# A change to a kernel

A Trainium2 kernel in raw Bass. Each change is traced through the code before it is run; then its result is given, and at the end why.

## The inputs

From the reference program:

~~~python
D_MODEL = 1024
BATCH = 1
SEQ = 256
DEPTH = 1
DEC_BATCH = 8
DEC_SEQ = 8
PAST_LEN = 2048
PAGE_SIZE = 128
CHUNK = 128
A_GROUPS = 8
A_GROUP_DIM = D_MODEL // 8
A_WIDTH = A_GROUPS * A_GROUP_DIM
POOL_WINDOWS = (2, 4, 8, 16)
POOL_GROUPS = len(POOL_WINDOWS)
POOL_GROUP_DIM = D_MODEL // 8
POOL_WIDTH = POOL_GROUPS * POOL_GROUP_DIM
POOL_HIST = max(POOL_WINDOWS) - 1
MEM_LEN = 256
MEM_HEADS = 4
MEM_HEAD_DIM = D_MODEL // 8
MEM_WIDTH = MEM_HEADS * MEM_HEAD_DIM
N_BRANCHES = 3
OFF_P = 2 * A_WIDTH
OFF_Q = OFF_P + POOL_WIDTH
OFF_G = OFF_Q + MEM_WIDTH
C_IN = OFF_G + N_BRANCHES * D_MODEL
N_EXPERTS = 32
TOP_K = 4
D_FF = D_MODEL
SWIGLU_LIMIT = 7.0
SWIGLU_ALPHA = 1.702
EXPERT_BLOCK = 128
LN_EPS = 1e-5
DN_ALPHA = (2 * DEPTH) ** 0.25
DN_BETA = (8 * DEPTH) ** -0.25
kernel_name = 'gated_hybrid_chunkmlp_pool_memattn_moe'
~~~

The reference program's inputs, by name, type and shape:

~~~text
x_prompt: float32 [1, 256, 1024]
x_sample: float32 [8, 8, 1024]
state_pool: float32 [1, 8, 15, 512]
cache_mem_k: float32 [1, 8, 256, 4, 128]
cache_mem_v: float32 [1, 8, 256, 4, 128]
mem_prompt: float32 [1, 256, 1024]
w_in: float32 [1, 1024, 6144]
b_in: float32 [1, 6144]
ln_v_g: float32 [1, 1024]
ln_v_b: float32 [1, 1024]
w_s: float32 [1, 8, 128, 128]
b_s: float32 [1, 8, 128]
w_a_out: float32 [1, 1024, 1024]
w_pool: float32 [1, 4, 128, 128]
ls_pool: float32 [1, 512]
w_b_out: float32 [1, 512, 1024]
w_mk: float32 [1, 1024, 512]
w_mv: float32 [1, 1024, 512]
w_m_out: float32 [1, 512, 1024]
w_o: float32 [1, 1024, 1024]
ln1_g: float32 [1, 1024]
ln1_b: float32 [1, 1024]
w_r: float32 [1, 1024, 32]
b_r: float32 [1, 32]
w1: float32 [1, 32, 1024, 2048]
b1: float32 [1, 32, 2048]
w2: float32 [1, 32, 1024, 1024]
b2: float32 [1, 32, 1024]
ln2_g: float32 [1, 1024]
ln2_b: float32 [1, 1024]
~~~

## The kernel

This version passes the check below. Parts that the changes do not touch are left out, as marked.

~~~python
from contextlib import ExitStack
import concourse.bass as bass
from concourse import mybir
F32 = mybir.dt.float32
F32R = mybir.dt.float32r
BF16 = mybir.dt.bfloat16
I32 = mybir.dt.int32
ALU = mybir.AluOpType
ACT = mybir.ActivationFunctionType
AX = mybir.AxisListType
P = 128
D = 1024
KD = D // P
HALF = D // 2
SEQ, NB, LS = 256, 8, 8
T = SEQ + NB * LS
ROWS = [128, 128, 64]
# ... lines 18 to 21 left out
NE, TOPK = 32, 4
# ... lines 23 to 29 left out
RING = 12
HR = 6
SEG = HIST + LS
# ... lines 33 to 38 stand in the diff
    s += [(w, i) for w in ("kc", "vc") for i in range(4)]
    for i in range(4):
        s += [("gA", i), ("wa", i)]
# ... lines 42 to 45 left out
def head_tiles():
# ... lines 47 to 58 left out
        t += [("gA", 2 * i), ("gA", 2 * i + 1), ("wa", 2 * i), ("wa", 2 * i + 1)]
    t += [("yb", g) for g in range(PG)]
    for g, w in (("gB", "wb"), ("gM", "wm")):
# ... lines 62 to 69 stand in the diff
SPLITS = [key for key in SLOTS if key[0] not in ("mem", "kc", "vc")]
BIG = 2 * SLOT
BIGS = RING // 2
# ... lines 73 to 77 left out
def build(nc, a, o):
    ctx = ExitStack()
    with ctx:
        def sem(name):
            return ctx.enter_context(nc.semaphore(name))
# ... lines 83 to 88 left out
        def at(name, shape, off, dt=F32):
            return nc.alloc_sbuf_tensor_at(name, shape, dt, offset=off)
        def small(name, shape, dt=F32):
            n = 4
            for x in shape[1:]:
                n *= x
            return at(name, shape, region(n), dt)
# ... lines 96 to 121 left out
        x_lo = at("x_lo", [P, 3, D], rC, F32R)
        rD = region(10240)
        xT_hi = at("xT_hi", [P, KD, T], rD, F32R)
        x1T = at("x1T", [P, KD, T], rD)
# ... lines 126 to 138 left out
        x_hi = at("x_hi", [P, 3, D], rE, F32R)
# ... lines 140 to 155 left out
        rJ = region(10240)
        wsT = at("wsT", [P, GA, P], rJ)
        bd = at("bd", [NB * LS, GA, NB * LS], rJ + 4096)
        bsb = at("bsb", [P, GA, P], rJ + 6144)
        histr = at("histr", [NB * HIST, PG * P], rJ)
        PTs = at("PTs", [P, 2, NB, HEADS, LS], rJ + 7680)
        hT = at("hT", [P, KD, T], rJ)
# ... lines 163 to 168 stand in the diff
        uT = at("uT", [P, KD, T], rH)
        aT_lo = at("aT_lo", [P, KD, T], rH, F32R)
        b1x = at("b1x", [3 * NE, 2 * D], rH)
# ... lines 172 to 178 left out
        upper = small("upper", [P, P], BF16)
        ones = small("ones", [P, P], BF16)
        slotj = small("slotj", [P, CAP])
        slotj_i = at("slotj_i", [P, CAP], rJ, I32)
        bdmask = small("bdmask", [NB * LS, NB, LS])
        rep8 = small("rep8", [LS, NB, LS])
# ... lines 185 to 190 stand in the diff
        thr = small("thr", [1, PASSES - 1])
        rW = region(2048)
        wpool = at("wpool", [P, PG, P], rW)
        wr_g = at("wr_g", [P, KD, NE], rW)
        gb1 = small("gb1", [P, 2, KD])
# ... lines 196 to 208 left out
        lg = small("lg", [P, 3, NE])
        top8 = small("top8", [P, 3, 8])
        gt = at("gt", [P, 3, NE], rH)
        eq = at("eq", [P, 3, NE], rH + 384)
        ceq = at("ceq", [P, 3, NE], rH + 768)
        mask = small("mask", [P, 3, NE], BF16)
        nsel = small("nsel", [P, 3])
        ge = at("ge", [P, 3, NE], rH + 1152)
# ... lines 217 to 222 left out
        ps = ctx.enter_context(nc.psum_tensor("ps", [P, 8, 512], F32))
        slot_full = [sem(f"slot_full{i}") for i in range(HR)]
        big_full = [sem(f"big_full{i}") for i in range(BIGS)]
        spare_full = sem("spare_full")
        slot_free = sem("slot_free")
        bank_full = [sem(f"bank_full{i}") for i in range(8)]
        bank_free = [sem(f"bank_free{i}") for i in range(8)]
        x_in = [sem(f"x_in{tt}") for tt in range(3)]
        bias_in, vparam_in, const_in, ws_in, hist_in, ln_in, b1_in, b2_in = (sem(n) for n in (
            "bias_in", "vparam_in", "const_in", "ws_in", "hist_in", "ln_in", "b1_in", "b2_in"))
        cv_out, mkv_out, pout_out, hist_out, y_out = (sem(n) for n in (
            "cv_out", "mkv_out", "pout_out", "hist_out", "y_out"))
        consts, ops_pool, ops_dve = sem("consts"), sem("ops_pool"), sem("ops_dve")
# ... lines 236 to 242 stand in the diff
            "sm_max", "sm_done", "qmask_ready", "d_ready", "h_added"))
        norm2_ready = sem("norm2_ready")
        x1_left, x1_right, y_left, y_right, right_normal = (sem(n) for n in (
            "x1_left", "x1_right", "y_left", "y_right", "right_normal"))
        lg_ready, ge_ready, mask_ready, ebias_ready, npass_ready = (sem(n) for n in (
            "lg_ready", "ge_ready", "mask_ready", "ebias_ready", "npass_ready"))
        slots_moved, pick_ready, sel_ready, pickg_ready, pickT_turned, pickT_ready = (sem(n) for n in (
            "slots_moved", "pick_ready", "sel_ready", "pickg_ready", "pickT_turned", "pickT_ready"))
        x_halved, x_split, rows_done, rows_copied = (sem(n) for n in (
            "x_halved", "x_split", "rows_done", "rows_copied"))
        xg_done, xg_ready, up_done, gm_ready, lin_ready = (sem(n) for n in (
            "xg_done", "xg_ready", "up_done", "gm_ready", "lin_ready"))
        sg_ready, act_ready, act_turned, actT_ready = (sem(n) for n in (
            "sg_ready", "act_ready", "act_turned", "actT_ready"))
        last_done, last_added = sem("last_done"), sem("last_added")
        y_done, y_left_out, y_right_out, part_done, part_added = (sem(n) for n in (
            "y_done", "y_left_out", "y_right_out", "part_done", "part_added"))
        def bank(*key):
            return ps[:, TILES[key] % 8, :]
        def full(*key):
            return bank_full[TILES[key] % 8], TILES[key] // 8 + 1
        def fills(*key):
            return bank_full[TILES[key] % 8], 1
        def frees(*key):
            return bank_free[TILES[key] % 8], 1
        def copied(*key):
            return bank_free[TILES[key] % 8], TILES[key] // 8 + 1
# ... lines 270 to 308 left out
        GB, LB, XG, AT, YB, O0, ST = 0, 1, 2, 4, 5, 6, 7
        PAIRS = NE // 2
        LAST_PARTS = (4, 0, 1, 2, 3)
        LAST_BANKS = (AT, ST, YB, XG, O0)
        UP_PARTS = [(GB, 0), (GB, 1), (LB, 0), (LB, 1)]
        def norm_half(link, buf, tt, side, g, b):
            r, c = slice(0, ROWS[tt]), slice(HALF * side, HALF * side + HALF)
            v = buf[r, tt, c]
            link(nc.vector.scalar_tensor_tensor(out=v, in0=v, scalar=mv[r, tt, 0:1], in1=g[r, c],
                                                op0=ALU.subtract, op1=ALU.mult))
            return nc.vector.scalar_tensor_tensor(out=v, in0=v, scalar=rstd[r, tt:tt + 1], in1=b[r, c],
# ... lines 320 to 326 stand in the diff
            slots = list(SLOTS)
            for m in range(2):
                sp.dma_start(x[:, m, :], a["x_prompt"][P * m:P * m + P, :]).then_inc(x_in[m], 16)
            sp.dma_start(x[0:64, 2, :], a["x_sample"]).then_inc(x_in[2], 16)
            for n, key in enumerate(slots):
# ... lines 332 to 400 left out
            for h in range(2):
                sp.dma_start(o["y_s"][:, HALF * h:HALF * h + HALF], y2[64 * h:64 * h + 64, :]).then_inc(y_out, 16)
# ... lines 403 to 405 left out
            for h in range(2):
                sp.wait_ge(y_left, 3 + h)
                sp.dma_start(o["y_p"][P:2 * P, HALF * h:HALF * h + HALF],
                             yacc[:, 1, HALF * h:HALF * h + HALF]).then_inc(y_out, 16)
            sp.wait_ge(y_out, 80)
        @block.gpsimd
        def _(pool):
            n = [0]
            def link(ins):
                n[0] += 1
                ins.then_inc(ops_pool, 1)
                pool.wait_ge(ops_pool, n[0])
            def select(out, op, fill, base, pattern, mult):
                return pool.affine_select(out=out, in_=out, compare_op=op, fill=fill, base=base,
                                          pattern=pattern, channel_multiplier=mult)
            link(pool.memset(ident[:, :], 0.0))
            select(ident[:, :], ALU.not_equal, 1.0, 0, [[-1, P]], 1).then_inc(consts, 1)
            pool.memset(ones_f[:, :], 1.0).then_inc(consts, 1)
            link(pool.memset(upper_f[:, :], 1.0))
            select(upper_f[:, :], ALU.is_gt, 0.0, 0, [[1, P]], -1).then_inc(consts, 1)
            link(pool.memset(bdmask[:, :, :], 1.0))
            link(select(bdmask[:, :, :], ALU.is_ge, 0.0, 0, [[-LS, NB], [0, LS]], 1))
            select(bdmask[:, :, :], ALU.is_ge, 0.0, LS - 1, [[LS, NB], [0, LS]], -1).then_inc(consts, 1)
            link(pool.memset(rep8[:, :, :], 0.0))
            select(rep8[:, :, :], ALU.not_equal, 1.0, 0, [[0, NB], [-1, LS]], 1).then_inc(consts, 1)
# ... lines 431 to 438 left out
            pool.iota(slotj_i[:, :], [[1, CAP]], base=1, channel_multiplier=0).then_inc(consts, 1)
            pool.iota(pos_i[:, :], [[1, HIST + 1]], base=1, channel_multiplier=0).then_inc(consts, 1)
            for i in range(PASSES - 1):
# ... lines 442 to 447 stand in the diff
                    pool.wait_ge(w_high, SPLITS.index(key) + 1)
                    pool.tensor_tensor(ring_lo[:, SLOTS[key] % HR, :], slot(*key),
                                       w_hi[:, SPLITS.index(key) % 2, :].bitcast(F32), ALU.subtract)\
                        .then_inc(w_low, 1)
            at_v, at_mk, at_mv, at_q, at_gate, at_b = (
                SPLITS.index((w, 0)) for w in ("v", "mk", "mv", "q", "gA", "gB"))
            pool.wait_ge(w_high, 1)
            pool.tensor_tensor(channels(ring_lo[:, 0, :], 1), channels(ring[:, 0, :], 1),
                               channels(w_hi[:, 0, :], 1).bitcast(F32), ALU.subtract).then_inc(w_low, 1)
            lows(*SPLITS[at_v + 1:at_mk])
            pool.wait_ge(*copied("ws", 0))
            pool.wait_ge(*copied("ws", 1))
            select(wsT[:, :, :], ALU.is_ge, 0.0, 0, [[0, GA], [1, P]], -1).then_inc(wsT_ready, 1)
# ... lines 461 to 467 left out
            for m in range(2):
                pool.wait_ge(*copied("mv", m))
            pool.dma_start(o["mv"].rearrange("(m p) c -> p m c", m=2), mvp[:, :, :]).then_inc(mkv_out, 16)
            for m in range(2):
                pool.wait_ge(*copied("mkp", m))
            pool.dma_start(o["mk"].rearrange("(m p) c -> p m c", m=2), mkp[:, :, :]).then_inc(mkv_out, 16)
            lows(*SPLITS[at_gate:at_gate + 2])
            pool.wait_ge(*copied("pout", 0))
# ... lines 476 to 479 left out
            pool.memset(ones_l[:, :], 1.0).then_inc(ones_ready, 1)
            for i, w in enumerate(("ln1_g", "ln1_b")):
                pool.dma_start(gb1[:, i, :].rearrange("p (j k) -> p j k", k=2),
                               a[w].rearrange("(j p k) -> p j k", p=P, k=2)).then_inc(gb1_in, 16)
# ... lines 484 to 493 left out
            def right_half(nth, buf, tt, g, b):
                r, c = slice(0, ROWS[tt]), slice(HALF, D)
# ... lines 496 to 505 stand in the diff
            pool.wait_ge(pout_out, 32)
            pool.wait_ge(hist_out, 16)
        @block.scalar
        def _(act):
# ... lines 510 to 513 left out
            def high(*key):
# ... lines 515 to 518 left out
                act.copy(w_hi[:, i % 2, :], slot(*key)).then_inc(w_high, 1)
            def high_after(*key):
                high(*SPLITS[SPLITS.index(key) + 2])
            for k in range(KD):
                act.wait_ge(*full("xT", k))
                act.copy(xT_hi[:, k, :], bank("xT", k)[:, 0:T]).then_inc(x_high, 1)
            act.wait_ge(w_high, 1)
            high("v", 1)
            def root(nth, tt):
                r = slice(0, ROWS[tt])
                act.wait_ge(var_ready, nth)
                act.activation(rstd[r, tt:tt + 1], rstd[r, tt:tt + 1], ACT.Sqrt).then_inc(std_ready, 1)
            def normal_right(nth, buf, tt, done):
                r = slice(0, ROWS[tt])
                act.wait_ge(rstd_ready, nth)
                act.activation(buf[r, tt, HALF:D], buf[r, tt, HALF:D], ACT.Identity, bias=shift[r, tt:tt + 1],
                               scale=rstd[r, tt:tt + 1]).then_inc(done, 1)
            act.wait_ge(*copied("bias", 0))
            for c in range(KD):
                act.wait_ge(*full("v", c))
                act.activation(vT[:, c, :], bank("v", c)[:, 0:T], ACT.Gelu_apprx_tanh,
                               bias=bT[:, BIAS["v"] + c:BIAS["v"] + c + 1]).then_inc(*frees("v", c))
                if c % 2:
                    high_after("v", c // 2)
            for c in range(KD):
                act.wait_ge(*full("u", c))
                act.activation(uT[:, c, :], bank("u", c)[:, 0:T], ACT.Gelu_apprx_tanh,
                               bias=bT[:, BIAS["u"] + c:BIAS["u"] + c + 1]).then_inc(*frees("u", c))
# ... lines 547 to 555 left out
            for i in range(2):
                act.wait_ge(*full("mk", i))
                act.copy(mkT[:, 2 * i:2 * i + 2, :], bank("mk", i).rearrange("p (h m) -> p h m", h=2))\
                    .then_inc(*frees("mk", i))
                high_after("mk", i)
            for g in range(GA):
                act.wait_ge(a_ready, g + 1)
                act.copy(aT_hi[:, g, :], uT[:, g, :]).then_inc(a_high, 1)
# ... lines 564 to 579 left out
            for h in range(HEADS):
# ... lines 581 to 585 left out
                ins.then_inc(*frees("sc", h))
            for hp in range(2):
                for b in range(1, NB, 2):
                    act.wait_ge(*full("kt", hp, b))
                    act.copy(kTs[:, b, :, :], bank("kt", hp, b).rearrange("p (h m) -> p h m", h=2))\
                        .then_inc(*frees("kt", hp, b))
                act.wait_ge(sm_max, HEADS + hp + 1)
                act.activation(Ps[:, hp, :], bank("ss", hp)[:, 0:MEM], ACT.Exp, bias=nmx[:, 8 + hp:9 + hp],
                               scale=SCALE, accum_out=ssum[:, 8 + hp:9 + hp]).then_inc(*frees("ss", hp))
            for kind, h in (("pt", 0), ("pt", 1), ("o", 0), ("pt", 2), ("o", 1), ("pt", 3), ("o", 2), ("o", 3)):
                act.wait_ge(*full(kind, h))
                if kind == "pt":
                    act.copy(PT[:, h % 2, :, :], bank("pt", h).rearrange("p (m l) -> p m l", m=2))\
                        .then_inc(*frees("pt", h))
                else:
                    act.copy(oT_hi[:, h, 0:SEQ], bank("o", h)[:, 0:SEQ]).then_inc(o_high, 1)
            act.wait_ge(*full("sv", 0))
            act.copy(sov[:, 0, :], bank("sv", 0)).then_inc(*frees("sv", 0))
            for i in range(2):
                high_after("p", i)
            def gate(kind, c, n):
# ... lines 607 to 609 left out
                act.activation(gbuf[:, n % 4, :], bank(kind, c)[:, 0:T], ACT.Sigmoid,
                               bias=bT[:, BIAS[kind] + c:BIAS[kind] + c + 1]).then_inc(*frees(kind, c))
# ... lines 612 to 620 left out
            for gk, wk, first in (("gB", "wb", KD), ("gM", "wm", 2 * KD)):
                for i in range(2):
# ... lines 623 to 626 left out
                    if wk == "wm":
                        for c in range(4 * i, 4 * i + 4):
                            act.wait_ge(h_added, KD + c + 1)
                            act.copy(hT_hi[:, c, :], hT[:, c, :]).then_inc(h_high, 1)
# ... lines 631 to 633 left out
            def halve(tt):
                r = slice(0, ROWS[tt])
                act.wait_ge(x1_left, TILE_ORDER.index(tt) + 1)
                act.wait_ge(x1_right, TILE_ORDER.index(tt) + 1)
                act.copy(x_hi[r, tt, :], x[r, tt, :]).then_inc(x_halved, 1)
            root(4, 2)
            normal_right(4, x, 2, x1_right)
# ... lines 641 to 654 stand in the diff
                act.copy(xrow[:, HALF * h:HALF * h + HALF], ps[:, XG + h, :]).then_inc(rows_copied, 1)
            def gathered(g, h):
                act.wait_ge(xg_done, 2 * g + h + 1)
                for k in range(4 * h, 4 * h + 4):
                    ins = act.activation(xg[:, k, :, :].rearrange("p e c -> p (e c)"),
                                         ps[:, XG + h, P * (k % 4):P * (k % 4) + P], ACT.Identity,
                                         bias=gb1[:, 1, k:k + 1], scale=gb1[:, 0, k:k + 1])
                ins.then_inc(xg_ready, 1)
            def pair(q, i):
                for par in range(2):
# ... lines 665 to 669 left out
                    act.activation(actT[:, :, :, :], ps[:, AT, :].rearrange("p (c h s) -> p c h s", c=4, h=2),
                                   ACT.Copy, scale=1.0 / SW_ALPHA).then_inc(actT_ready, 1)
                    if par == 1:
                        gathered(q * (PAIRS + 1) + i + 1, 0)
                    act.wait_ge(y_done, e + 1)
                    act.copy(ypair[CAP * par:CAP * par + CAP, 0:512], ps[0:CAP, YB, :]).then_inc(y_left_out, 1)
# ... lines 676 to 682 stand in the diff
            act.wait_ge(ln_in, 64)
            for i, to in enumerate((g2s, b2ln)):
                for h in range(2):
                    r = slice(64 * h, 64 * h + 64)
                    act.copy(to[r, :], ln2[r, i, HALF * h:HALF * h + HALF]).then_inc(norm2_ready, 1)
# ... lines 688 to 707 left out
        def _(dve):
            n = [0]
            def link(ins):
                n[0] += 1
                ins.then_inc(ops_dve, 1)
                dve.wait_ge(ops_dve, n[0])
            def moments(tt, parts, nth):
                r = slice(0, ROWS[tt])
                link(dve.bn_aggr(mv[r, tt, :], stats[r, tt, 0:parts, :].rearrange("p c s -> p (c s)")))
                dve.tensor_scalar(rstd[r, tt:tt + 1], mv[r, tt, 1:2], EPS, None, ALU.add).then_inc(var_ready, 1)
# ... lines 718 to 721 left out
            def inverse(tt, nth):
                r = slice(0, ROWS[tt])
                dve.wait_ge(std_ready, nth)
                link(dve.reciprocal(rstd[r, tt:tt + 1], rstd[r, tt:tt + 1]))
                dve.tensor_scalar(shift[r, tt:tt + 1], mv[r, tt, 0:1], rstd[r, tt:tt + 1], -1.0,
                                  ALU.mult, ALU.mult).then_inc(rstd_ready, 1)
            def x_lower(k):
                dve.wait_ge(*full("xT", k))
                dve.wait_ge(x_high, k + 1)
                dve.tensor_tensor(xT_lo[:, k, :], bank("xT", k)[:, 0:T], xT_hi[:, k, :].bitcast(F32), ALU.subtract)\
                   .then_inc(*frees("xT", k))
# ... lines 733 to 739 left out
            dve.tensor_tensor(channels(ring_lo[:, 0, :], 0), channels(ring[:, 0, :], 0),
                              channels(w_hi[:, 0, :], 0).bitcast(F32), ALU.subtract).then_inc(first_low, 1)
# ... lines 742 to 880 left out
            for i in range(2):
                dve.wait_ge(*full("so", i))
                cols = slice(SEQ + 32 * i, SEQ + 32 * i + 32)
# ... lines 884 to 924 left out
            for g in range(PG):
                dve.wait_ge(yb_high, g + 1)
                dve.scalar_tensor_tensor(out=ybT_lo[:, g, :], in0=bank("yb", g)[:, 0:T],
                                         scalar=bT[:, LS_COL + g:LS_COL + g + 1],
                                         in1=ybT_hi[:, g, :].bitcast(F32), op0=ALU.mult, op1=ALU.subtract)\
                   .then_inc(*frees("yb", g))
            dve.wait_ge(gb1_in, 32)
# ... lines 932 to 935 left out
            dve.tensor_reduce(wr_bs[:, :], wr_b[:, :, :].rearrange("p k e -> p e k"), AX.X, ALU.add)\
               .then_inc(wr_ready, 1)
# ... lines 938 to 946 left out
            for g, w in (("gB", "wb"), ("gM", "wm")):
# ... lines 948 to 950 left out
                for c in range(KD):
                    dve.wait_ge(*full(w, c))
                    dve.wait_ge(*copied(g, c))
                    dve.tensor_tensor(gbuf[:, c % 4, :], bank(w, c)[:, 0:T], gbuf[:, c % 4, :], ALU.mult)\
                       .then_inc(*frees(w, c))
                    dve.wait_ge(*copied(w, c))
                    dve.tensor_tensor(hT[:, c, :], hT[:, c, :], gbuf[:, c % 4, :], ALU.add).then_inc(h_added, 1)
# ... lines 958 to 962 left out
            dve.tensor_tensor(brb[:, :], bank("rb", 0)[:, 0:NE], brb[:, :], ALU.add).then_inc(*frees("rb", 0))
            for s, tt in TOKEN_ORDER:
# ... lines 965 to 967 left out
                cols = slice(256 * s, 256 * (s + n_slots))
                dve.scalar_tensor_tensor(out=x[r, tt, cols], in0=x[r, tt, cols], scalar=ALPHA,
                                         in1=out[r, 0:256 * n_slots], op0=ALU.mult, op1=ALU.add)\
                   .then_inc(*frees("wo", s, tt))
# ... lines 972 to 974 left out
                dve.wait_ge(*copied("wo", s, tt))
                for j in range(n_slots):
                    ins = dve.bn_stats(stats[r, tt, s + j, :], x[r, tt, 256 * (s + j):256 * (s + j + 1)])
                if s + n_slots == 4:
                    nth = TILE_ORDER.index(tt)
                    link(ins)
                    moments(tt, 4, 4 + nth)
                    inverse(tt, 4 + nth)
                    normal_left(tt).then_inc(x1_left, 1)
# ... lines 984 to 996 stand in the diff
                ins = dve.max(out=top8[:, tt, :], in_=lg[:, tt, :])
            link(ins)
            fourth = top8[:, :, TOPK - 1:TOPK].broadcast_to([P, 3, NE])
# ... lines 1000 to 1015 stand in the diff
            dve.scalar_tensor_tensor(out=slotv[:, 0:2, 0:NE], in0=rk[:, 0:2, :], scalar=1.0, in1=mask[:, 0:2, :],
                                     op0=ALU.add, op1=ALU.mult)
            dve.scalar_tensor_tensor(out=slotv[0:64, 2, 0:NE], in0=rk[0:64, 2, :], scalar=1.0,
                                     in1=mask[0:64, 2, :], op0=ALU.add, op1=ALU.mult)
            dve.tensor_reduce(cmax[:, 0:1], rk[0:1, 3, :], AX.X, ALU.max).then_inc(*frees("rank", 0))
            dve.wait_ge(*copied("rank", 0))
# ... lines 1022 to 1032 left out
            def right_output(e, par):
                row = CAP * par
                dve.wait_ge(y_done, e + 1)
                dve.tensor_copy(ypair[row:row + CAP, HALF:D], ps[CAP:2 * CAP, YB, :]).then_inc(y_right_out, 1)
            def total(t):
                return y2 if t == 4 else yacc[:, t // 2, HALF * (t % 2):HALF * (t % 2) + HALF]
            def add_part(m, t):
                dve.wait_ge(part_done, 5 * m + t + 1)
                dve.tensor_tensor(total(t), ps[:, O0 + t % 2, :], total(t), ALU.add).then_inc(part_added, 1)
            def pair(q, i, first=False):
                n = q * PAIRS + i
                dve.wait_ge(rows_done, 2 * (q * (PAIRS + 1) + i + 1))
                picks(i + 1)
                for par in range(2):
                    for tt in range(3):
                        r = slice(0, ROWS[tt])
                        ins = dve.tensor_scalar(pickg[r, tt, par, :], slotj[r, :],
                                                slotv[r, tt, bass.ds(2 * i + par, 1)],
# ... lines 1051 to 1057 stand in the diff
                                                      in1=ln1[r, 0, :], op0=ALU.mult, op1=ALU.mult))
                        link(dve.scalar_tensor_tensor(out=yacc[r, tt, :], in0=ln1[r, 1, :], scalar=ALPHA,
                                                      in1=yacc[r, tt, :], op0=ALU.mult, op1=ALU.add))
                    dve.tensor_copy(y2[64:P, :], yacc[0:64, 2, HALF:D])
                if not first:
                    for t in range(4):
                        add_part(n - 1, t)
                for par in range(2):
                    e = 2 * n + par
                    dve.wait_ge(up_done, e + 1)
                    dve.tensor_scalar(gm[:, :], ps[:, GB, :], SW_LIMIT, None, ALU.min).then_inc(gm_ready, 1)
# ... lines 1069 to 1072 left out
                    dve.scalar_tensor_tensor(out=act_s[:, :], in0=lin[:, :], scalar=1.0, in1=sg[:, :],
                                             op0=ALU.add, op1=ALU.mult).then_inc(act_ready, 1)
# ... lines 1075 to 1080 left out
                dve.tensor_copy(pickT[:, :], ps[:, ST, 0:T]).then_inc(pickT_ready, 1)
                right_output(2 * n + 1, 1)
            dve.wait_ge(pout_out, 32)
# ... lines 1084 to 1089 stand in the diff
            dve.wait_ge(npass_ready, 1)
            dve.wait_ge(ge_ready, 1)
            link(dve.tensor_tensor(ge[:, :, :], ge[:, :, :], mask[:, :, :], ALU.mult))
            link(dve.tensor_reduce(gsum[:, :], ge[:, :, :], AX.X, ALU.add))
# ... lines 1094 to 1100 left out
            with dve.If(passes > 1):
                with dve.Fori(1, passes) as q:
                    dve.wait_ge(rows_done, q * (2 * PAIRS + 2))
# ... lines 1104 to 1110 left out
            def last_add(t):
                nth = LAST_PARTS.index(t) + 1
                dve.wait_ge(last_done, nth)
                dve.tensor_tensor(total(t), ps[:, LAST_BANKS[t], :], total(t), ALU.add).then_inc(last_added, 1)
                dve.wait_ge(last_added, nth)
# ... lines 1116 to 1136 left out
            dve.scalar_tensor_tensor(out=y2, in0=y2, scalar=rstd[:, 2:3], in1=b2ln[:, :],
                                     op0=ALU.mult, op1=ALU.add).then_inc(y_left, 1)
# ... lines 1139 to 1144 left out
        def _(pe):
            def opens(*key):
                if TILES[key] >= 8:
                    pe.wait_ge(bank_free[TILES[key] % 8], TILES[key] // 8)
                return bank(*key)
            def contract(out, pairs):
                last = len(pairs) - 1
                for k, (lhsT, rhs) in enumerate(pairs):
                    ins = pe.matmul(out, lhsT, rhs, start=(k == 0), stop=(k == last))
                return ins
            def to_channels(kind, c, rhs, nk=KD):
                per_slot = SLOT // nk // P
                key = kind, c // per_slot
                cols = slice(P * (c % per_slot), P * (c % per_slot) + P)
# ... lines 1159 to 1321 left out
            for hp in range(2):
# ... lines 1323 to 1326 left out
                ins.then_inc(*fills("pst", hp))
            for hp in range(2):
                pe.wait_ge(*copied("pst", hp))
            for i in range(2):
# ... lines 1331 to 1337 left out
                ins.then_inc(*fills("sv", i))
# ... lines 1339 to 1343 left out
            ins.then_inc(*fills("hist", 0))
            for i in range(2):
                pe.wait_ge(*copied("sv", i))
# ... lines 1347 to 1349 left out
                ins.then_inc(*fills("so", i))
            for g in range(PG):
                pe.wait_ge(*copied("p", g))
# ... lines 1353 to 1355 left out
            ins.then_inc(*fills("pout", 0))
# ... lines 1357 to 1362 left out
            for g in range(PG):
                pe.wait_ge(d_ready, g + 1)
                pe.matmul(opens("yb", g)[:, 0:T], wpool[:, g, :], dT[:, g, :], start=True, stop=True)\
                  .then_inc(*fills("yb", g))
            for gk, wk, rhs in (("gB", "wb", ybT), ("gM", "wm", oT)):
                for i in range(2):
                    for c in range(4 * i, 4 * i + 4):
                        to_channels(gk, c, xT)
                    for key in (("yb", c) for c in range(PG)) if wk == "wb" else (
                            ("o", 0), ("o", 1), ("o", 2), ("o", 3), ("so", 0), ("so", 1)):
                        pe.wait_ge(*copied(*key))
                    for c in range(4 * i, 4 * i + 4):
                        to_channels(wk, c, rhs, 4)
            pe.wait_ge(ones_ready, 1)
            pe.wait_ge(wr_ready, 1)
            pe.matmul(opens("rb", 0)[:, 0:NE], ones_l[:, :], wr_bs[:, :], start=True, stop=True)\
              .then_inc(*fills("rb", 0))
            to_tokens("wo", hT_parts, h_high, h_low)
# ... lines 1381 to 1405 stand in the diff
                pairs = [(ones[0:ROWS[j], 0:m], mask[0:ROWS[j], j, :]) for j in range(tt)]
                if tt < 3:
                    pairs.append((upper[0:m, 0:m], mask[0:m, tt, :]))
                ins = contract(out[0:m, NE * tt:NE * tt + NE], pairs)
            ins.then_inc(*fills("rank", 0))
            for key, n in TILES.items():
                if n >= len(TILES) - 8:
                    pe.wait_ge(*copied(*key))
            def gather_rows(g, h):
                pe.wait_ge(pick_ready, g + 1)
                contract(ps[:, XG + h, :],
                         [(pick[0:ROWS[tt], tt, :, :].rearrange("p e s -> p (e s)"),
                           part[0:ROWS[tt], tt, HALF * h:HALF * h + HALF])
                          for tt in range(3) for part in (x_hi, x_lo)]).then_inc(rows_done, 1)
            def gather_turn(g, h):
                pe.wait_ge(rows_copied, 2 * g + h + 1)
                for k in range(4):
                    c = HALF * h + 2 * P * (k // 2)
                    every_other = xrow[:, c:c + 2 * P].rearrange("s (p k) -> s k p", k=2)[:, k % 2, :]
                    ins = pe.transpose(ps[:, XG + h, P * k:P * k + P], every_other, ident[:, :])
                ins.then_inc(xg_done, 1)
# ... lines 1427 to 1431 left out
            def part(out, t):
# ... lines 1433 to 1440 left out
            def combine_part(m, t):
# ... lines 1442 to 1447 left out
                part(ps[:, O0 + t % 2, :], t).then_inc(part_done, 1)
            def pair(q, i, first=False):
                n = q * PAIRS + i
                g = q * (PAIRS + 1) + i
                for par in range(2):
# ... lines 1453 to 1455 left out
                    for k in range(KD):
# ... lines 1457 to 1468 left out
                        for p, (b, hh) in enumerate(UP_PARTS):
                            ins = pe.matmul(ps[CAP * hh:CAP * hh + CAP, b, :], xg[:, k, par, :],
                                            big[:, w1_big, SLOT * kk + 512 * p:SLOT * kk + 512 * p + 512],
                                            start=False, stop=(k == KD - 1))
                        if kk == 1:
# ... lines 1474 to 1479 stand in the diff
                    if par == 1:
                        gather_turn(g + 1, 0)
# ... lines 1482 to 1497 left out
                    for j in range(2):
# ... lines 1499 to 1508 left out
                        for kk in range(4):
                            for dh in range(2):
                                ins = pe.matmul(ps[CAP * dh:CAP * dh + CAP, YB, :], actT[:, kk, j, :],
                                                w[:, kk, 512 * dh:512 * dh + 512], start=False,
# ... lines 1513 to 1526 stand in the diff
            pe.wait_ge(npass_ready, 1)
            passes = pe.value_load(npass[0:1, 0:1], min_val=1, max_val=PASSES)
            with pe.If(passes > 1):
# ... lines 1530 to 1540 left out
            for t in LAST_PARTS:
                if LAST_BANKS[t] == XG:
                    pe.wait_ge(xg_ready, passes * (2 * PAIRS + 2))
                part(ps[:, LAST_BANKS[t], :], t).then_inc(last_done, 1)
# ... lines 1545 to 1557 left out
    arrays, ins, outs = {}, {}, {}
# ... lines 1559 to 1562 left out
        ins[name] = nc.dram_tensor(f"in_{name}", v.shape, _mybir.dt.from_np(v.dtype), kind="ExternalInput").ap()
# ... lines 1564 to 1568 left out
~~~

## The check

Each version is built for the chip and then run in the instruction-level simulator with its race detector on. The run must end, and the outputs must be finite and agree with the reference within bounds. A version can fail by a data race, a semaphore race, a deadlock, NaN or inf, wrong values, a read of memory that it has not written, or a refusal by the build. The simulator fills memory that was never written with NaN and refuses most reads of bytes that still belong to an earlier tile.

## Change 1, to the kernel above

~~~diff
--- before.py
+++ after.py
@@ -33,6 +33,8 @@
 EXT = HIST + SEQ + NB * SEG
 TOKEN_ORDER = [x for s in (0, 2) for x in ((s, 0), (s, 1), (s, 2), (s + 1, 0), (s + 1, 1))]
 TILE_ORDER = (2, 0, 1)
+ROUTER_COL = {2: 0, 0: 64, 1: 192}
+QUAD_COLS = [slice(0, 192), slice(192, T)]
 def head_slots():
     s = [("v", i) for i in range(4)] + [("u", i) for i in range(4)] + [("mem", 0)]
     s += [(w, i) for w in ("mk", "mv", "q", "p") for i in range(2)]
@@ -62,8 +64,8 @@
         for i in range(2):
             t += [(g, 4 * i + c) for c in range(4)] + [(w, 4 * i + c) for c in range(4)]
     t += [("rb", 0)] + [("wo",) + x for x in TOKEN_ORDER]
-    t += [("x1T", 2, 0), ("x1T", 2, 1), ("x1T", 0, 0), ("x1T", 0, 1), ("rt", 2)]
-    return t + [("x1T", 1, 0), ("x1T", 1, 1), ("rt", 0), ("rt", 1), ("rank", 0)]
+    t += [("x1T", tt, h) for tt in TILE_ORDER for h in range(2)]
+    return t + [("quad", 0), ("quad", 1), ("rt", 2), ("rt", 0), ("rt", 1), ("rank", 0)]
 SLOTS = {key: n for n, key in enumerate(head_slots())}
 TILES = {key: n for n, key in enumerate(head_tiles())}
 NH = len(SLOTS)
@@ -163,6 +165,7 @@
         hT_lo = at("hT_lo", [P, KD, T], rJ, F32R)
         xg = at("xg", [P, KD, 2, CAP], rJ)
         act_s = at("act_s", [P, 512], rJ + 4096)
+        quads = at("quads", [P, T], rJ + 4096)
         actT = at("actT", [P, 4, 2, CAP], rJ + 6144)
         pickT = at("pickT", [P, T], rJ + 8192)
         rH = region(10240)
@@ -185,6 +188,7 @@
         selcol = small("selcol", [3 * NE, NE + 2])
         sel = small("sel", [3 * NE, 2, CAP], BF16)
         zeros32 = small("zeros32", [P, NE])
+        quad_sum = small("quad_sum", [P, NE])
         pos_i = at("pos_i", [P, HIST + 1], rJ + 256, I32)
         pos_f = at("pos_f", [P, HIST + 1], rJ + 320)
         ratio = small("ratio", [P, PG, HIST + 1])
@@ -236,7 +240,7 @@
         first_low = sem("first_low")
         w_high, w_low, x_high, mem_high, a_high, a_low, o_high, yb_high, h_high, h_low = (sem(n) for n in (
             "w_high", "w_low", "x_high", "mem_high", "a_high", "a_low", "o_high", "yb_high", "h_high", "h_low"))
-        gb1_in, ones_ready, wr_ready, rt_bias = (sem(n) for n in ("gb1_in", "ones_ready", "wr_ready", "rt_bias"))
+        gb1_in, ones_ready, wr_ready, quad_sum_ready = (sem(n) for n in ("gb1_in", "ones_ready", "wr_ready", "quad_sum_ready"))
         v_norm, wsT_ready, a_ready = (sem(n) for n in ("v_norm", "wsT_ready", "a_ready"))
         var_ready, std_ready, rstd_ready = sem("var_ready"), sem("std_ready"), sem("rstd_ready")
         sm_max, sm_done, qmask_ready, d_ready, h_added = (sem(n) for n in (
@@ -320,7 +324,7 @@
                                                   op0=ALU.mult, op1=ALU.add)
         def turned(copy, tt, h):
             m = ROWS[tt]
-            copy(x1T[:, 4 * h:4 * h + 4, P * tt:P * tt + m],
+            copy(x1T[:, 4 * h:4 * h + 4, ROUTER_COL[tt]:ROUTER_COL[tt] + m],
                  bank("x1T", tt, h)[:, 0:4 * m].rearrange("p (k t) -> p k t", k=4)).then_inc(*frees("x1T", tt, h))
         @block.sync
         def _(sp):
@@ -442,6 +446,12 @@
                 ins = pool.memset(thr[:, i:i + 1], float(CAP * (i + 1)))
             ins.then_inc(consts, 1)
             pool.memset(zeros32[:, :], 0.0).then_inc(consts, 1)
+            link(pool.memset(quad_sum[:, :], 0.0))
+            for j in range(4):
+                ins = select(quad_sum[:, :], ALU.not_equal, 1.0, -NE * j, [[-1, NE]], 1)
+                if j < 3:
+                    link(ins)
+            ins.then_inc(quad_sum_ready, 1)
             pool.dma_start(o["pool_s"][:, 0:HIST - LS, :], a["state_pool"][:, LS:HIST, :]).then_inc(hist_out, 16)
             def lows(*keys):
                 for key in keys:
@@ -496,10 +506,12 @@
                 pool.wait_ge(right_normal, nth)
                 link(pool.tensor_tensor(buf[r, tt, c], buf[r, tt, c], g[r, c], ALU.mult))
                 return pool.tensor_tensor(buf[r, tt, c], buf[r, tt, c], b[r, c], ALU.add)
-            pool.wait_ge(x_halved, 1)
             pool.wait_ge(*full(*last_use("wo", 3)))
-            pool.tensor_tensor(x_lo[0:64, 2, :], x[0:64, 2, :], x_hi[0:64, 2, :].bitcast(F32), ALU.subtract)\
-                .then_inc(x_split, 1)
+            for tt in (2, 0):
+                r = slice(0, ROWS[tt])
+                pool.wait_ge(x_halved, TILE_ORDER.index(tt) + 1)
+                pool.tensor_tensor(x_lo[r, tt, :], x[r, tt, :], x_hi[r, tt, :].bitcast(F32), ALU.subtract)\
+                    .then_inc(x_split, 1)
             right_half(1, yacc, 0, ln2[:, 0, :], ln2[:, 1, :]).then_inc(y_right, 1)
             pool.wait_ge(cv_out, 16)
             pool.wait_ge(mkv_out, 32)
@@ -641,14 +653,12 @@
             halve(2)
             root(5, 0)
             normal_right(5, x, 0, x1_right)
-            for h in range(2):
-                act.wait_ge(*full("x1T", 2, h))
-                turned(act.copy, 2, h)
+            halve(0)
             root(6, 1)
             normal_right(6, x, 1, x1_right)
-            halve(0)
-            act.wait_ge(*full("x1T", 1, 1))
-            turned(act.copy, 1, 1)
+            for tt, h in ((2, 0), (2, 1), (1, 1)):
+                act.wait_ge(*full("x1T", tt, h))
+                turned(act.copy, tt, h)
             halve(1)
             def rows_gathered(g, h):
                 act.wait_ge(rows_done, 2 * g + h + 1)
@@ -676,7 +686,6 @@
                 gathered(q * (PAIRS + 1) + i + 1, 1)
             for h in range(2):
                 rows_gathered(0, h)
-            for h in range(2):
                 gathered(0, h)
             act.wait_ge(lg_ready, 1)
             act.activation(ge[:, :, :], ge[:, :, :], ACT.Exp).then_inc(ge_ready, 1)
@@ -984,13 +993,13 @@
             for tt, h in ((0, 0), (0, 1), (1, 0)):
                 dve.wait_ge(*full("x1T", tt, h))
                 turned(dve.tensor_copy, tt, h)
+            for h in range(2):
+                dve.wait_ge(*full("quad", h))
+                dve.tensor_copy(quads[:, QUAD_COLS[h]], bank("quad", h)[:, 0:QUAD_COLS[h].stop - QUAD_COLS[h].start])\
+                   .then_inc(*frees("quad", h))
             dve.wait_ge(*copied("rb", 0))
             for tt in TILE_ORDER:
                 r = slice(0, ROWS[tt])
-                if tt < 2:
-                    dve.wait_ge(x_halved, TILE_ORDER.index(tt) + 1)
-                    dve.tensor_tensor(x_lo[r, tt, :], x[r, tt, :], x_hi[r, tt, :].bitcast(F32), ALU.subtract)\
-                       .then_inc(x_split, 1)
                 dve.wait_ge(*full("rt", tt))
                 dve.tensor_tensor(lg[r, tt, :], bank("rt", tt)[r, 0:NE], brb[r, :], ALU.add).then_inc(*frees("rt", tt))
                 dve.wait_ge(*copied("rt", tt))
@@ -1000,16 +1009,19 @@
             dve.tensor_tensor(eq[:, :, :], lg[:, :, :], fourth, ALU.is_equal)
             link(dve.tensor_tensor(gt[:, :, :], lg[:, :, :], fourth, ALU.is_gt))
             link(dve.tensor_reduce(nsel[:, :], gt[:, :, :], AX.X, ALU.add))
-            dve.tensor_scalar(nsel[:, :], nsel[:, :], -1.0, float(TOPK), ALU.mult, ALU.add)
             for tt in range(3):
-                ins = dve.tensor_tensor_scan(ceq[:, tt, :], eq[:, tt, :], zeros32[:, :], 0.0, ALU.add, ALU.add)
+                ins = dve.tensor_tensor_scan(ceq[:, tt, :], eq[:, tt, :], zeros32[:, :], nsel[:, tt:tt + 1],
+                                             ALU.add, ALU.add)
             link(ins)
-            link(dve.tensor_tensor(ceq[:, :, :], ceq[:, :, :], nsel[:, :].unsqueeze(2).broadcast_to([P, 3, NE]),
-                                   ALU.is_le))
-            link(dve.tensor_tensor(eq[:, :, :], eq[:, :, :], ceq[:, :, :], ALU.mult))
+            link(dve.scalar_tensor_tensor(out=eq[:, :, :], in0=ceq[:, :, :], scalar=float(TOPK), in1=eq[:, :, :],
+                                          op0=ALU.is_le, op1=ALU.mult))
             dve.tensor_tensor(mask[:, :, :], gt[:, :, :], eq[:, :, :], ALU.add).then_inc(mask_ready, 1)
-            dve.tensor_tensor(ge[:, :, :], lg[:, :, :], top8[:, :, 0:1].broadcast_to([P, 3, NE]), ALU.subtract)\
-               .then_inc(lg_ready, 1)
+            def last_lower(h):
+                c = slice(HALF * h, HALF * h + HALF)
+                dve.tensor_tensor(x_lo[:, 1, c], x[:, 1, c], x_hi[:, 1, c].bitcast(F32), ALU.subtract)\
+                   .then_inc(x_split, 1)
+            dve.wait_ge(x_halved, 3)
+            last_lower(0)
             dve.wait_ge(mask_ready, 1)
             rk = bank("rank", 0)[:, 0:4 * NE].rearrange("p (t e) -> p t e", t=4)
             dve.wait_ge(*full("rank", 0))
@@ -1051,7 +1063,7 @@
                                                 gates[r, tt, bass.ds(2 * i + par, 1)], ALU.is_equal, ALU.mult)
                 ins.then_inc(pickg_ready, 1)
                 if first:
-                    dve.wait_ge(x_split, 3)
+                    dve.wait_ge(x_split, 4)
                     for tt in (2, 0, 1):
                         r = slice(0, ROWS[tt])
                         link(dve.scalar_tensor_tensor(out=yacc[r, tt, :], in0=x[r, tt, :], scalar=ALPHA,
@@ -1084,6 +1096,9 @@
             picks(0)
             for par in range(2):
                 choose(par, par)
+            last_lower(1)
+            dve.tensor_tensor(ge[:, :, :], lg[:, :, :], top8[:, :, 0:1].broadcast_to([P, 3, NE]), ALU.subtract)\
+               .then_inc(lg_ready, 1)
             link(dve.tensor_scalar(late[:, :], thr[:, :], cmax[:, 0:1], None, ALU.is_lt))
             link(dve.tensor_reduce(cmax[:, 1:2], late[:, :], AX.X, ALU.add))
             dve.tensor_scalar(npass[:, :], cmax[:, 1:2], 1.0, None, ALU.add).then_inc(npass_ready, 1)
@@ -1381,25 +1396,35 @@
             def keep_clock(out, n):
                 for _ in range(n):
                     pe.matmul(out[:, 0:P], ident[:, :], ident[:, :], start=True, stop=True)
-            for key in [key for key in TILES if key[0] in ("x1T", "rt")]:
-                tt = key[1]
+            for tt in TILE_ORDER:
                 m, nth = ROWS[tt], TILE_ORDER.index(tt) + 1
-                out = opens(*key)
-                if key[0] == "x1T":
-                    pe.wait_ge((x1_left, x1_right)[key[2]], nth)
+                for h in range(2):
+                    out = opens("x1T", tt, h)
+                    pe.wait_ge((x1_left, x1_right)[h], nth)
                     for k in range(4):
-                        c = HALF * key[2] + 2 * P * (k // 2)
+                        c = HALF * h + 2 * P * (k // 2)
                         every_other = x[0:m, tt, c:c + 2 * P].rearrange("s (p k) -> s k p", k=2)[:, k % 2, :]
                         ins = pe.transpose(out[:, m * k:m * k + m], every_other, ident[0:m, 0:m])
-                else:
-                    if tt == 2:
-                        keep_clock(out, 4)
+                    ins.then_inc(*fills("x1T", tt, h))
+            for part, tiles in enumerate(((2, 0), (1,))):
+                cols = QUAD_COLS[part]
+                out = opens("quad", part)
+                for tt in tiles:
                     for h in range(2):
                         pe.wait_ge(*copied("x1T", tt, h))
-                    ins = contract(out[0:m, 0:NE], [(x1T[:, k, P * tt:P * tt + m], wr_g[:, k, :]) for k in range(KD)])
-                ins.then_inc(*fills(*key))
+                for k in range(KD):
+                    j = NE * (k % 4)
+                    ins = pe.matmul(out[j:j + NE, 0:cols.stop - cols.start], wr_g[:, k, :], x1T[:, k, cols],
+                                    start=(k < 4), stop=(k >= 4))
+                ins.then_inc(*fills("quad", part))
+            pe.wait_ge(quad_sum_ready, 1)
+            for tt in TILE_ORDER:
+                out = opens("rt", tt)
+                pe.wait_ge(*copied("quad", 1 if tt == 1 else 0))
+                pe.matmul(out[0:ROWS[tt], 0:NE], quads[:, ROUTER_COL[tt]:ROUTER_COL[tt] + ROWS[tt]], quad_sum[:, :],
+                          start=True, stop=True).then_inc(*fills("rt", tt))
             out = opens("rank", 0)
-            keep_clock(out, 9)
+            keep_clock(out, 5)
             pe.wait_ge(mask_ready, 1)
             for tt in range(4):
                 m = ROWS[tt] if tt < 3 else P
@@ -1474,6 +1499,8 @@
                             ins.then_inc(slot_free if k < KD - 1 else up_done, 1)
                         if par == 0 and not first and 1 <= k <= 4:
                             combine_part(n - 1, k - 1)
+                        if par == 0 and first and k == 0:
+                            gather_turn(0, 1)
                     gather_rows(g + 1, par)
                     if par == 0 and not first:
                         combine_part(n - 1, 4)
@@ -1513,14 +1540,14 @@
                                                 stop=(j == 1 and kk == 3))
                         ins.then_inc(slot_free if j == 0 else y_done, 1)
                 gather_turn(g + 1, 1)
-            keep_clock(ps[:, XG, :], 5)
+            keep_clock(ps[:, XG, :], 2)
             pe.wait_ge(x_split, 3)
-            for h in range(2):
-                gather_rows(0, h)
-            for h in range(2):
-                gather_turn(0, h)
+            gather_rows(0, 0)
             pe.wait_ge(ebias_ready, 1)
             up_bias(0, 0)
+            gather_turn(0, 0)
+            pe.wait_ge(x_split, 4)
+            gather_rows(0, 1)
             pair(0, 0, first=True)
             with pe.Fori(1, PAIRS) as i:
                 pair(0, i)
~~~

### Trace

1. The hunks, in order.
- `ROUTER_COL` and `QUAD_COLS` give x1T columns: tile 2 at 0..63, tile 0 at 64..191, tile 1 at 192..319.
- The tile list becomes six x1T, two quad, three rt and one rank, two more than before.
- `quads` is [P,320] at rJ+4096. `quad_sum` is a small [P,32].
- Semaphore `rt_bias` gives way to `quad_sum_ready`.
- `turned` writes at the new columns.
- Pool builds `quad_sum`, and also lowers x tile 0 into `x_lo`, incrementing `x_split` twice.
- ACT reorders the halves and copies, and interleaves `rows_gathered` with `gathered`.
- DVE copies the quads, drops its `x_lo` work for tiles 0 and 1, folds nsel into the scan, and adds `last_lower(0)` and `last_lower(1)`. Its `ge` subtraction moves later.
- PE gets the quad matmuls, the rt sum matmuls, shorter clock fillers, and split gathers with `x_split` waits of 3 and 4.

2. Quad matmul. For k=0..7, j is 0, 32, 64, 96, 0, 32, 64, 96. The output is 32 partitions by 192 or 128 columns. `start=(k < 4)` opens each quadrant once and k=4..7 adds to it. Would the start at k=1 clear the bits of k=0? The Trainium skill's PSUM page says that the cleared region is the bank on the quadrants written, and groups in different quadrants are independent. Each quadrant ends with `stop` at k=j/32+4. The width of 192 fp32 fits one bank, and output starts at 0/32/64/96 are legal column tiles.

3. Sum matmul. `select` tests p - e - 32j != 0 and fills 1.0 elsewhere, so after j=0..3 `quad_sum[p,e]` is 1 exactly where p mod 32 = e. Each of the first three selects is linked, and the fourth carries `quad_sum_ready`. PE waits for it. The product of `quads[:, tokens]` with `quad_sum` is token by expert, the sum over four partial products: the same logits. Tile 2 reads quads 0..63 and tile 0 reads 64..191, both from quad 0. Tile 1 reads 192..319 and waits on quad 1. The values are right.

4. Bytes of `quads`: rJ+4096..rJ+5375. `xg` is 8*2*64*4 = 4096 bytes, so it ends at rJ+4095. `hT_lo` covers the place, but its wo matmuls are finished when DVE sees the later quad tiles full. `act_s` starts at the same byte, and DVE writes it only after it has waited for all three rt tiles, whose matmuls read `quads`. No overlap in time remains.

5. Banks. With x1T at n..n+5, quad takes n+6 and n+7, rt n+8..n+10, and rank n+11. rt 2 needs x1T(2,0) free, which ACT does. rt 0 needs x1T(2,1), rt 1 needs x1T(0,0), and rank needs x1T(0,1). All four are copied before quad 0 can be computed. Before using fixed banks, PE waits on the last eight tiles. The shift by two does no harm.

6. Waits among ACT, DVE and PE in this part. `halve(0)` needs x1_left 2 from DVE and x1_right 2 from ACT's own preceding work. `root(6, 1)` follows, and DVE's wait for it comes after x1_left 2, so both advance. ACT then copies (2,0), (2,1), (1,1) while DVE copies (0,0), (0,1), (1,0). PE transposes in order 2, 0, 1, none needing a later copy. This part ends.

7. Selection. The scan starts at nsel, linked beforehand, and gives the count of greater values plus the running equals. `is_le` with 4, times eq, matches the old comparison against 4 - nsel. `ceq` is linked before its read, and `eq` before the mask. The later `ge` subtraction precedes `lg_ready`, for which ACT waits before the Exp.

8. Startup gather. PE does row gather (0,0), bias, turn (0,0), wait 4, row gather (0,1), then turn (0,1) inside the first pair after k=0. ACT does rows 0, gathered 0, rows 1, gathered 1. Rows 1 needs only `rows_done` 2. Does the first pair need xg half 1 before k=0? The xg waits in the pair are in left-out lines, so nothing is concluded there. DVE reaches its fourth `x_split` increment without any printed wait on those turns.

9. Who increments `x_split`? Pool does it for tiles 2 and 0: two increments, after `x_halved` 1 and 2. DVE does it in `last_lower(0)` after `x_halved` 3, and in `last_lower(1)` after `picks(0)` and two `choose` calls. The total is 4. Before the change the total was 3 and PE waited for 3, so the source of each increment did not matter. Now PE's first wait is `pe.wait_ge(x_split, 3)`, one short of the total.

10. Which sets reach 3? The intended one is Pool 2 + DVE 1. Another is Pool 1 + DVE 2: `x_lo` tile 2 is written, Pool is still subtracting tile 0, and DVE has done both halves of tile 1. Then `gather_rows(0, 0)` reads `x_lo[0:128, 0, 0:512]` with nothing ordering it after Pool's write.

11. Does anything force Pool's second increment before `last_lower(1)`? Between its two increments DVE waits on `mask_ready`, rank and `pout_out`, and Pool itself has waited for `pout_out` before its subtractions. Rank comes from PE, which waits there on `mask_ready` and bank frees, not on Pool's `x_lo`. `x_halved` 3 comes from ACT, which never waits on `x_split`. After the tile 0 subtraction Pool goes to `right_half(1, yacc, ...)`, end-of-kernel work gated by `right_normal`, so it gives DVE no signal in between. The bodies of `picks` and `choose` are left out; to close the gap they would have to wait on something that follows PE's wait for 3. The printed PE order has `up_bias` and the gathers consuming the selections of those calls, so such a wait is not suggested. In practice Pool probably finishes earlier, but only by timing.

12. Is the later wait sound? `pe.wait_ge(x_split, 4)` and DVE's `dve.wait_ge(x_split, 4)` ask for the total, so all four writes are ordered before `gather_rows(0, 1)` and the yacc work. Only the value 3 is ambiguous. Pool's own reads are sound: `x_halved` 2 follows both normalised halves of tile 0, and its wo wait precedes the overwrite.

13. Weighing. The router arithmetic, banks and aliasing close. The remaining defect is the intermediate threshold on a semaphore incremented by two unordered engines; a race detector that tracks which increments can meet a wait should report this on any schedule. The unordered `x_lo` read is its consequence. The unseen xg wait is the smaller risk. The forecast is a semaphore race at `x_split` 3.

Verdict before the run: it fails with a semaphore race (chance of passing: 10 in 100).

### Result

The version failed with a semaphore race.

~~~text
SemaphoreRace: DVE (I-2005) increments semaphore 193:x_split from 3 to 4 and is not ordered after PE (I-5483)'s wait for it >= 3, which can be met by Pool (I-769) (incremented it to 1), Pool (I-771) (incremented it to 2) and also by Pool (I-769) (incremented it to 1) and this update: on hardware the wait may pass after either.
~~~

## Trying a fix

Steps 9 to 11 found it: DVE I-2005 is `last_lower(1)` raising `x_split` from 3 to 4, PE I-5483 waits for 3, and Pool I-769 and I-771 are the tile 2 and tile 0 subtractions. The second DVE increment must follow all three counted ones.

~~~diff
--- before.py
+++ after.py
@@ -1097,4 +1097,5 @@
             for par in range(2):
                 choose(par, par)
+            dve.wait_ge(x_split, 3)
             last_lower(1)
             dve.tensor_tensor(ge[:, :, :], lg[:, :, :], top8[:, :, 0:1].broadcast_to([P, 3, NE]), ALU.subtract)\
~~~

Before `last_lower(1)` only Pool's two increments and `last_lower(0)` exist, so DVE's wait for 3 needs all of them, and the fourth is ordered after everything PE's wait counts. Neither Pool nor ACT waits on DVE's later work to supply them, so no cycle is visible. Waits for 4 still ask for the total. The remaining risk is a hidden second fault, likely around the left-out `xg_ready` waits in the first pair. Chance of passing: 84 in 100.

The patched version passed the check.

The run confirms that DVE's wait for 3 closes the race without a deadlock; nothing was run on a chip. It is a cure: Pool's tile 0 write now precedes the fourth increment. What it gives up is overlap, since `last_lower(1)` and the DVE work behind it wait for Pool. "The second DVE increment must follow all three counted ones" is too strong: ordering it after PE's wait for 3 would satisfy the rule too.

## Why change 1 failed

For a wait below the total, an increment outside its count is safe if it is ordered after the wait, or after the increments that the wait counted; the race message applies this rule. Before the change the wait asked for the total, so no increment lay outside it.

On a chip the hole is real, since the skill pages describe the engines as independent processors ordered only by semaphores. Stale `x_lo` rows would need Pool to lag past both DVE halves, which is likely rare; not run.

The trace in hindsight. The forecast of the trace was right, and step 10 gave the set that matters. The deciding steps 9, 10 and 12 hold.

Step 11 rested partly on left-out lines, the bodies of `picks` and `choose`, and on a guess that they hold no ordering wait; the message settles that doubt, since it reports the DVE increment as not ordered after PE's wait, and lets that increment help to meet the wait without Pool I-771. Its sentence that those bodies "would have to wait on something that follows PE's wait for 3" is too narrow: a wait on something that follows Pool's second increment would close the gap too, as the patch does. Step 8 left the xg waits inside the first pair open; the patched version leaves PE's and ACT's startup order alone and passes, so no deadlock lies there for the simulator. Step 13's "on any schedule" is supported only by this one report.

To carry over. Where increments of one semaphore are not all ordered among themselves and a wait asks for less than their total, list every set of increments that can reach that value. If one set omits a write the waiter needs, the count does not prove that write.
